# Start-up of the mixer: input scaling, sum of squares for the first norm, and the first gate projections

A Trainium2 kernel in Tile, reviewed for correctness before it was run.

## The reference

~~~python
import math
import jax, jax.numpy as jnp
from jax import lax
import numpy as np
D_MODEL = 2048
BATCH = 1
SEQ = 256
DEPTH = 1
N_META = 16
GRID_W = 64
ROPE_THETA = 10000.0
EPS = 1e-6
RET_HEADS = 8
RET_DK = 64
RET_DV = 128
RET_CHUNK = 128
DIFF_HEADS = 4
DIFF_DH = 128
DIFF_DV = 2 * DIFF_DH
Q_BLOCK = 128
NA_HEADS = 16
NA_DH = 64
NA_WIN_R = 8
NA_WIN_C = 16
RET_OUT_W = RET_HEADS * RET_DV
DIFF_OUT_W = DIFF_HEADS * DIFF_DV
NA_OUT_W = NA_HEADS * NA_DH
D_FF = 5504
CONV_W = 3
IN_SIZES = (
    RET_HEADS * RET_DK, RET_HEADS * RET_DK, RET_HEADS * RET_DV, RET_HEADS * RET_DV,
    2 * DIFF_HEADS * DIFF_DH, 2 * DIFF_HEADS * DIFF_DH, DIFF_HEADS * DIFF_DV,
    NA_HEADS * NA_DH, NA_HEADS * NA_DH, NA_HEADS * NA_DH,
    3 * D_MODEL,
)
IN_WIDTH = sum(IN_SIZES)
kernel_name = "hybrid_retention_diffattn_natten_encoder"
f32 = jnp.float32
def rms_norm(x, g):
    xf = x.astype(f32)
    y = xf * lax.rsqrt(jnp.mean(xf * xf, axis=-1, keepdims=True) + EPS)
    return (y * g.astype(f32)).astype(x.dtype)
def rope(x, pos):
    d = x.shape[-1]
    inv = jnp.power(ROPE_THETA, -jnp.arange(0, d, 2, dtype=f32) / d)
    ang = pos.astype(f32)[:, None] * inv[None, :]
    cos, sin = jnp.cos(ang), jnp.sin(ang)
    xf = x.astype(f32)
    x1, x2 = xf[..., : d // 2], xf[..., d // 2:]
    return jnp.concatenate([x1 * cos - x2 * sin, x1 * sin + x2 * cos], axis=-1).astype(x.dtype)
def to_heads(t, n):
    b, l, w = t.shape
    return t.reshape(b, l, n, w // n).transpose(0, 2, 1, 3)
def merge_heads(t):
    b, h, l, d = t.shape
    return t.transpose(0, 2, 1, 3).reshape(b, l, h * d)
def retention_scan(q, k, v, log_gamma, strict):
    b, h, lp, dk = q.shape
    dv = v.shape[-1]
    c = RET_CHUNK
    nc = lp // c
    qc = q.reshape(b, h, nc, c, dk)
    kc = k.reshape(b, h, nc, c, dk)
    vc = v.reshape(b, h, nc, c, dv)
    idx = jnp.arange(c, dtype=f32)
    diff = idx[:, None] - idx[None, :]
    keep = (diff > 0) if strict else (diff >= 0)
    lg = log_gamma[:, None, None]
    dmat = jnp.where(keep[None], jnp.exp(jnp.where(keep, diff, 0.0)[None] * lg), 0.0)
    s = jnp.einsum('bhncd,bhnsd->bhncs', qc, kc) * dmat[None, :, None].astype(q.dtype)
    o_intra = jnp.einsum('bhncs,bhnse->bhnce', s, vc)
    k_dec = jnp.exp((c - 1 - idx)[None, :] * log_gamma[:, None]).astype(q.dtype)
    kv = jnp.einsum('bhncd,bhnce->nbhde', kc * k_dec[None, :, None, :, None], vc).astype(f32)
    chunk_dec = jnp.exp(c * log_gamma)[None, :, None, None]
    def step(state, kv_n):
        return state * chunk_dec + kv_n, state
    _, prev = lax.scan(step, jnp.zeros((b, h, dk, dv), f32), kv)
    q_dec = jnp.exp((idx + 1)[None, :] * log_gamma[:, None]).astype(q.dtype)
    o_inter = jnp.einsum('bhncd,nbhde->bhnce', qc * q_dec[None, :, None, :, None], prev.astype(q.dtype))
    return (o_intra + o_inter).reshape(b, h, lp, dv)
def retention_branch(q, k, v, g, pos, log2_dec_f, log2_dec_b, out_gain):
    q = rope(to_heads(q, RET_HEADS), pos)
    k = rope(to_heads(k, RET_HEADS), pos) * (RET_DK ** -0.5)
    v = to_heads(v, RET_HEADS)
    L = q.shape[2]
    P = (-L) % RET_CHUNK
    lg_f = jnp.log1p(-jnp.exp2(-log2_dec_f.astype(f32)))
    lg_b = jnp.log1p(-jnp.exp2(-log2_dec_b.astype(f32)))
    pad_front = lambda t: jnp.pad(t, ((0, 0), (0, 0), (P, 0), (0, 0)))
    pad_back = lambda t: jnp.pad(t, ((0, 0), (0, 0), (0, P), (0, 0)))
    flip = lambda t: jnp.flip(t, axis=2)
    o_f = retention_scan(pad_front(q), pad_front(k), pad_front(v), lg_f, False)[:, :, P:]
    o_b = flip(retention_scan(pad_back(flip(q)), pad_back(flip(k)), pad_back(flip(v)), lg_b, True)[:, :, :L])
    o = rms_norm(o_f + o_b, out_gain.reshape(RET_HEADS, 1, RET_DV))
    return merge_heads(o) * jax.nn.silu(g)
def diff_branch(q, k, v, pos, q_gain, k_gain, lam_vecs, out_gain, lambda_init):
    b, L, _ = q.shape
    q = q.reshape(b, L, DIFF_HEADS, 2, DIFF_DH).transpose(0, 2, 3, 1, 4)
    k = k.reshape(b, L, DIFF_HEADS, 2, DIFF_DH).transpose(0, 2, 3, 1, 4)
    v = to_heads(v, DIFF_HEADS)
    q = rope(rms_norm(q, q_gain), pos)
    k = rope(rms_norm(k, k_gain), pos)
    lv = lam_vecs.astype(f32)
    lam = jnp.exp(jnp.sum(lv[0] * lv[1])) - jnp.exp(jnp.sum(lv[2] * lv[3])) + lambda_init
    scale = DIFF_DH ** -0.5
    P = (-L) % Q_BLOCK
    nb = (L + P) // Q_BLOCK
    qp = jnp.pad(q, ((0, 0), (0, 0), (0, 0), (0, P), (0, 0)))
    qb = qp.reshape(b, DIFF_HEADS, 2, nb, Q_BLOCK, DIFF_DH).transpose(3, 0, 1, 2, 4, 5)
    def block(qblk):
        s = jnp.einsum('bhiqd,bhikd->bhiqk', qblk, k).astype(f32) * scale
        p = jax.nn.softmax(s, axis=-1)
        a = p[:, :, 0] - lam * p[:, :, 1]
        return jnp.einsum('bhqk,bhke->bhqe', a.astype(v.dtype), v)
    o = lax.map(block, qb)
    o = o.transpose(1, 2, 0, 3, 4).reshape(b, DIFF_HEADS, nb * Q_BLOCK, DIFF_DV)[:, :, :L]
    o = rms_norm(o, out_gain) * (1.0 - lambda_init)
    return merge_heads(o)
def na_branch(q, k, v, q_gain, k_gain, rpb):
    q = rms_norm(to_heads(q, NA_HEADS), q_gain)
    k = rms_norm(to_heads(k, NA_HEADS), k_gain)
    v = to_heads(v, NA_HEADS)
    b, h, L, d = q.shape
    scale = NA_DH ** -0.5
    qm, qr = q[:, :, :N_META], q[:, :, N_META:]
    km, kr = k[:, :, :N_META], k[:, :, N_META:]
    vm, vr = v[:, :, :N_META], v[:, :, N_META:]
    S = qr.shape[2]
    rows = S // GRID_W
    wr = min(NA_WIN_R, rows)
    pm = jax.nn.softmax(jnp.einsum('bhqd,bhkd->bhqk', qm, km).astype(f32) * scale, axis=-1)
    om = jnp.einsum('bhqk,bhkd->bhqd', pm.astype(v.dtype), vm)
    qg = qr.reshape(b, h, rows, GRID_W, d)
    kg = kr.reshape(b, h, rows, GRID_W, d)
    vg = vr.reshape(b, h, rows, GRID_W, d)
    col = jnp.arange(GRID_W)
    cstart = jnp.clip(col - NA_WIN_C // 2, 0, GRID_W - NA_WIN_C)
    col_ok = (col[None, :] >= cstart[:, None]) & (col[None, :] < cstart[:, None] + NA_WIN_C)
    dc_idx = jnp.clip(col[None, :] - col[:, None] + NA_WIN_C - 1, 0, 2 * NA_WIN_C - 2)
    rpb_c = rpb.astype(f32)[:, :, dc_idx]
    bias_c = jnp.where(col_ok[None, None], rpb_c, -1e30)
    def row_block(r):
        rs = jnp.clip(r - wr // 2, 0, rows - wr)
        q_r = lax.dynamic_index_in_dim(qg, r, axis=2, keepdims=False)
        k_b = lax.dynamic_slice_in_dim(kg, rs, wr, axis=2)
        v_b = lax.dynamic_slice_in_dim(vg, rs, wr, axis=2)
        dr_idx = rs + jnp.arange(wr) - r + NA_WIN_R - 1
        bias = jnp.take(bias_c, dr_idx, axis=1).transpose(0, 2, 1, 3)
        s_win = jnp.einsum('bhqd,bhrkd->bhqrk', q_r, k_b).astype(f32) * scale + bias[None]
        s_win = s_win.reshape(b, h, GRID_W, wr * GRID_W)
        s_meta = jnp.einsum('bhqd,bhmd->bhqm', q_r, km).astype(f32) * scale
        p = jax.nn.softmax(jnp.concatenate([s_win, s_meta], axis=-1), axis=-1).astype(v.dtype)
        nw = wr * GRID_W
        return (jnp.einsum('bhqk,bhkd->bhqd', p[..., :nw], v_b.reshape(b, h, nw, d))
                + jnp.einsum('bhqm,bhmd->bhqd', p[..., nw:], vm))
    o_rows = lax.map(row_block, jnp.arange(rows))
    o_real = o_rows.transpose(1, 2, 0, 3, 4).reshape(b, h, S, d)
    return merge_heads(jnp.concatenate([om, o_real], axis=2))
def conv_ffn(h, w_up, conv_w, conv_b, w_down):
    u = h @ w_up
    gate, val = u[..., :D_FF], u[..., D_FF:]
    gp = jnp.pad(gate, ((0, 0), (1, 1), (0, 0)))
    gate = gp[:, :-2] * conv_w[0] + gp[:, 1:-1] * conv_w[1] + gp[:, 2:] * conv_w[2] + conv_b
    return (jax.nn.silu(gate) * val) @ w_down
def setup_inputs(seed: int = 0) -> dict:
    key = jax.random.key(seed)
    ks = jax.random.split(key, 24)
    n = lambda k, shape, s: jax.random.normal(k, shape, f32) * s
    gain = lambda k, shape: 1.0 + 0.02 * jax.random.normal(k, shape, f32)
    base_dec = 5.0 + jnp.arange(RET_HEADS, dtype=f32)
    return {
        "x": n(ks[0], (BATCH, SEQ, D_MODEL), 1.0),
        "meta_tokens": n(ks[1], (N_META, D_MODEL), 1.0),
        "norm_mix": gain(ks[2], (DEPTH, D_MODEL)),
        "w_in": n(ks[3], (DEPTH, D_MODEL, IN_WIDTH), D_MODEL ** -0.5),
        "ret_log2_decay_f": base_dec[None] + 0.1 * jax.random.normal(ks[4], (DEPTH, RET_HEADS), f32),
        "ret_log2_decay_b": base_dec[None] + 0.1 * jax.random.normal(ks[5], (DEPTH, RET_HEADS), f32),
        "ret_out_gain": gain(ks[6], (DEPTH, RET_OUT_W)),
        "diff_q_gain": gain(ks[7], (DEPTH, DIFF_DH)),
        "diff_k_gain": gain(ks[8], (DEPTH, DIFF_DH)),
        "diff_lambda": n(ks[9], (DEPTH, 4, DIFF_DH), 0.1),
        "diff_out_gain": gain(ks[10], (DEPTH, DIFF_DV)),
        "na_q_gain": gain(ks[11], (DEPTH, NA_DH)),
        "na_k_gain": gain(ks[12], (DEPTH, NA_DH)),
        "na_rpb": n(ks[13], (DEPTH, NA_HEADS, 2 * NA_WIN_R - 1, 2 * NA_WIN_C - 1), 0.1),
        "w_br_ret": n(ks[14], (DEPTH, RET_OUT_W, D_MODEL), RET_OUT_W ** -0.5),
        "w_br_diff": n(ks[15], (DEPTH, DIFF_OUT_W, D_MODEL), DIFF_OUT_W ** -0.5),
        "w_br_na": n(ks[16], (DEPTH, NA_OUT_W, D_MODEL), NA_OUT_W ** -0.5),
        "w_out": n(ks[17], (DEPTH, D_MODEL, D_MODEL), D_MODEL ** -0.5),
        "norm_ffn": gain(ks[18], (DEPTH, D_MODEL)),
        "w_up": n(ks[19], (DEPTH, D_MODEL, 2 * D_FF), D_MODEL ** -0.5),
        "ffn_conv_w": n(ks[20], (DEPTH, CONV_W, D_FF), CONV_W ** -0.5),
        "ffn_conv_b": n(ks[21], (DEPTH, D_FF), 0.02),
        "w_down": n(ks[22], (DEPTH, D_FF, D_MODEL), D_FF ** -0.5),
    }
def reference(x, meta_tokens, norm_mix, w_in, ret_log2_decay_f, ret_log2_decay_b, ret_out_gain,
              diff_q_gain, diff_k_gain, diff_lambda, diff_out_gain, na_q_gain, na_k_gain, na_rpb,
              w_br_ret, w_br_diff, w_br_na, w_out, norm_ffn, w_up, ffn_conv_w, ffn_conv_b, w_down):
    b = x.shape[0]
    meta = jnp.broadcast_to(meta_tokens[None].astype(x.dtype), (b, N_META, x.shape[-1]))
    h = jnp.concatenate([meta, x], axis=1)
    L = h.shape[1]
    pos = jnp.arange(L)
    split_pts = np.cumsum(IN_SIZES)[:-1].tolist()
    for l in range(DEPTH):
        lambda_init = 0.8 - 0.6 * math.exp(-0.3 * l)
        u = rms_norm(h, norm_mix[l])
        (rq, rk, rv, rg, dq, dk, dv, nq, nk, nv, gates) = jnp.split(u @ w_in[l], split_pts, axis=-1)
        y_ret = retention_branch(rq, rk, rv, rg, pos, ret_log2_decay_f[l], ret_log2_decay_b[l], ret_out_gain[l])
        y_diff = diff_branch(dq, dk, dv, pos, diff_q_gain[l], diff_k_gain[l], diff_lambda[l],
                             diff_out_gain[l], lambda_init)
        y_na = na_branch(nq, nk, nv, na_q_gain[l], na_k_gain[l], na_rpb[l])
        g_ret, g_diff, g_na = jnp.split(jax.nn.sigmoid(gates), 3, axis=-1)
        merged = (g_ret * (y_ret @ w_br_ret[l]) + g_diff * (y_diff @ w_br_diff[l])
                  + g_na * (y_na @ w_br_na[l]))
        h = h + merged @ w_out[l]
        h = h + conv_ffn(rms_norm(h, norm_ffn[l]), w_up[l], ffn_conv_w[l], ffn_conv_b[l], w_down[l])
    return h[:, N_META:]
_drawn_inputs = setup_inputs
def setup_inputs(seed=0):
    import zlib
    import numpy as np
    out = dict(_drawn_inputs(seed))
    spreads = {}
    factors = {'norm_mix': 2.762,
     'ret_out_gain': 8.0,
     'diff_q_gain': 6.681,
     'diff_k_gain': 6.615,
     'diff_out_gain': 6.442,
     'na_q_gain': 8.0,
     'na_k_gain': 8.0,
     'na_rpb': 7.019,
     'norm_ffn': 4.193,
     'ffn_conv_b': 5.971}
    for name, (base, spread) in spreads.items():
        noise = np.random.default_rng([zlib.crc32(name.encode()), seed]).standard_normal(out[name].shape)
        drawn = base * np.exp(spread * noise) if base else spread * noise
        out[name] = __import__('jax').numpy.asarray(drawn.astype(out[name].dtype))
    for name, factor in factors.items():
        out[name] = (out[name] * factor).astype(out[name].dtype)
    return out
~~~

## The kernel before

This version passed the check below.

Parts that the change does not touch are left out, as marked.

~~~python
import numpy as np
import concourse.bass as bass
import concourse.tile as tile
from concourse import mybir
F32 = mybir.dt.float32
F32R = mybir.dt.float32r
AF = mybir.ActivationFunctionType
ALU = mybir.AluOpType
AX = mybir.AxisListType
PSUM = bass.MemoryType.PSUM
P = 128
D = 2048
KT = D // P
NM = 16
S = 256
L = NM + S
Q0 = NM - 2
NQ = L - Q0
FF = 5504
FT = FF // P
EPS = 1e-6
GW = 64
LAM0 = 0.2
PK, HB, RB = 4, 6, 5
KCH = ((NM, P), (NM + P, P), (0, NM))
V_NMIX, V_NFFN, V_CW, V_CB = 0, 16, 32, 161
V_DQG, V_DKG, V_NQG, V_NKG, V_RG, V_LAM, V_DOG, V_N = 204, 205, 206, 207, 208, 216, 220, 222
OFF = {}
# ... lines 29 to 34 left out
NWIN = _o // P
class Flow:
    def __init__(self, most=4):
        self.active, self.queue, self.units, self.most = [], [], [], most
    def start(self, gen):
        if next(gen, "end") != "end":
            self.active.append(gen)
    def tick(self):
        self.units = [g for g in self.units if next(g[1], "end") != "end"]
        self.active = [g for g in self.active if next(g, "end") != "end"]
# ... lines 45 to 51 left out
def body(tc, xT, wg0, win, wbr, wout, wup, wdn, vec, dec, rope_d, rope_r, dist, ident, nab, outT):
    nc = tc.nc
    V, A, T = nc.vector, nc.scalar, nc.tensor
    fixed = tc.tile_pool(name="fixed", bufs=1)
    wpool = tc.tile_pool(name="wts", bufs=3)
    ps = tc.tile_pool(name="ps", bufs=1, space=PSUM)
    with fixed as fx, wpool as wp, ps as pp:
# ... lines 59 to 62 left out
        flow = Flow()
        def weave(xs, ys):
            out, n = [], 0
            for i, x in enumerate(xs):
# ... lines 67 to 73 left out
        def dma_next():
            if st["dma"] < len(chunks):
                ap, nk = chunks[st["dma"]]
                raw = wp.tile([P, 8, P], F32, tag="raw", bufs=RB, name="raw")
                if st["dma"] < KT // 2:
                    k = 2 * st["dma"]
                    nc.sync.dma_start(xs[:, k:k + 2], xT[:, k:k + 2])
                if st["dma"] == 0:
                    for w0 in (0, 4):
                        nc.sync.dma_start(raw[:, w0:w0 + 4], ap[:, w0:w0 + 4])
                else:
                    nc.sync.dma_start(raw[:, :nk], ap)
                if st["dma"] == KT // 2:
                    nc.sync.dma_start(rd, rope_d)
                raws.append((raw, nk))
                st["dma"] += 1
        plan = []
        def prep_next():
            i = st["prep"]
            if i >= len(plan):
                return
            c, s, n = plan[i]
            while st["dma"] < c + RB and st["dma"] < len(chunks):
                dma_next()
            raw, _ = raws[c]
            hi = wp.tile([P, PK, P], F32R, tag="hi", bufs=HB, name="hi")
            lo = wp.tile([P, PK, P], F32R, tag="lo", bufs=HB, name="lo")
            A.copy(hi[:, :n], raw[:, s:s + n])
            V.tensor_sub(lo[:, :n], raw[:, s:s + n], hi[:, :n].bitcast(F32))
            halves.append((hi, lo, n))
            st["prep"] += 1
        def next_half():
            while st["prep"] < st["get"] + HB - 1 and st["prep"] < len(plan):
                prep_next()
            h = halves[st["get"]]
            st["get"] += 1
            return h
        def mm(out, nk, rh, rl, k0=0, first=True, last=True):
            k = 0
            while k < nk:
                hi, lo, n = next_half()
                for j in range(n):
# ... lines 116 to 120 left out
                if (k0 + k) % 8 == 0:
                    flow.tick()
        def mm_pair(out, nk, rp, k0=0, first=True, last=True):
            k = 0
            while k < nk:
                hi, lo, n = next_half()
                for j in range(n):
# ... lines 128 to 131 left out
        def pst(tag, bufs, name):
            return pp.tile([P, 512], F32, tag=tag, bufs=bufs, name=name)
# ... lines 134 to 137 left out
        vc = fx.tile([P, V_N], F32, name="vc")
        uu = fx.tile([P, KT, 2, L], F32R, tag="u", name="uu")
        uh, ul = uu[:, :, 0], uu[:, :, 1]
        idt = fx.tile([P, P], F32, name="idt")
        epst = fx.tile([P, 1], F32, name="epst")
        r1 = fx.tile([P, L], F32, tag="r", name="r1")
        nc.scalar.dma_start(vc, vec)
        V.memset(epst, EPS)
        def exp_tables():
            i = A.preload_act_table_set("natural_log_exp_and_others")
            for o in tabs["users"]:
                follow(i, o)
            tabs["load"], tabs["users"] = i, []
        tabs = {"load": None, "users": []}
        def follow(a, b):
            tc.add_manual_dep(a.ins, b.ins.name, mybir.DependencyInfo(
                mybir.DependencyClass.NoSync, mybir.DependencyReason.DATA), reason="table order")
        def lnexp(*a, **k):
            i = A.activation(*a, **k)
            follow(i, tabs["load"])
            tabs["users"].append(i)
        def other(*a, **k):
            i = A.activation(*a, **k)
            for o in tabs["users"]:
                follow(i, o)
            tabs["users"] = [i]
        def ones(name, val):
            t = fx.tile([P, P], F32, name=name)
            V.memset(t, val)
            return t
        def rsqrt(ms, eps, w, tmp):
            m, r, q = tmp(), tmp(), tmp()
            if isinstance(eps, float):
                lnexp(r[:, :w], ms, AF.Ln, bias=epst[:, 0:1])
            else:
                V.tensor_tensor(m[:, :w], ms, eps, ALU.add)
                lnexp(r[:, :w], m[:, :w], AF.Ln)
            lnexp(r[:, :w], r[:, :w], AF.Exp, scale=-0.5)
            A.activation(q[:, :w], r[:, :w], AF.Square)
            if isinstance(eps, float):
                V.scalar_tensor_tensor(m[:, :w], ms, eps, q[:, :w], op0=ALU.add, op1=ALU.mult)
            else:
                V.tensor_tensor(m[:, :w], m[:, :w], q[:, :w], ALU.mult)
            V.scalar_tensor_tensor(r[:, :w], m[:, :w], 3.0, r[:, :w], op0=ALU.subtract, op1=ALU.mult)
            return r
        attn = tc.tile_pool(name="attn", bufs=1)
        mid = tc.tile_pool(name="mid", bufs=1, side="right")
        with mid as md:
            at = attn.__enter__()
            tmp = lambda: at.tile([P, L], F32, tag="t", bufs=22, name="t")
            tmpr = lambda: at.tile([P, L], F32R, tag="t", bufs=22, name="tr")
            tri = lambda: at.tile([P, 3, NQ], F32, tag="t3", bufs=3, name="t3")
            duo = lambda: at.tile([P, 2, NQ], F32R, tag="t2", bufs=6, name="t2")
            vtile = lambda: at.tile([P, 2, P], F32R, tag="v", bufs=8, name="v")
            small = lambda w=2: at.tile([P, w], F32, tag="s%d" % w, bufs=8, name="s")
            exp_tables()
            nc.gpsimd.dma_start(idt, ident)
            o1 = ones("o1", 1.0 / P)
            warm = pst("tp", 2, "warm")
            for _ in range(14):
                T.matmul(warm[:, :P], o1, o1, start=True, stop=True)
            o2048 = ones("o2048", 1.0 / D)
            o64 = ones("o64", 0.0)
            V.memset(o64[0:64, 0:64], 1.0 / 64)
            V.memset(o64[64:128, 64:128], 1.0 / 64)
            rnd = {}
            for n, t in (("o1", o1), ("o64", o64)):
                rnd[n] = at.tile([P, P], F32R, name=n + "r")
                V.tensor_copy(rnd[n], t)
            vst = at.tile([P, 1024], F32R, name="vst")
            pbuf = at.tile([P, 3, NQ], F32R, name="pst")
            qm = at.tile([P, 8, 4], F32, name="qm")
            nc.gpsimd.memset(vst[:80].bitcast(F32), 0.0)
            nc.gpsimd.memset(pbuf[:80].bitcast(F32), 0.0)
            nc.gpsimd.memset(qm, 0.0)
            pturn = [0]
            epsq = at.tile([P, L], F32, name="epsq")
            dtab = at.tile([P, 4, L], F32, tag="rope", name="dtab")
            rd = at.tile([P, 2, L], F32, tag="nb", bufs=2, name="rd")
            rr = {}
            gns = at.tile([P, 8], F32, name="gns")
            decs = at.tile([P, 16], F32, name="decs")
            km = at.tile([P, 8, NM], F32, name="km")
            sig = md.tile([P, 8, NQ], F32, name="sig")
            xs = fx.tile([P, KT, L], F32, tag="res", name="xs")
            def scaled(k):
                g = vc[:, V_NMIX + k:V_NMIX + k + 1]
                A.activation(uh[:, k], xs[:, k], AF.Copy, scale=g)
                V.scalar_tensor_tensor(ul[:, k], xs[:, k], g, uh[:, k].bitcast(F32), op0=ALU.mult, op1=ALU.subtract)
            def start():
                for _ in range(4):
                    yield
                acc = [None, None]
                for k in range(KT):
                    q, i = tmp(), int(k % 3 == 0)
                    if i:
                        nc.gpsimd.tensor_tensor(q, xs[:, k], xs[:, k], ALU.mult)
                    else:
                        A.activation(q, xs[:, k], AF.Square)
                    if acc[i] is None:
                        acc[i] = q
                    else:
                        (nc.gpsimd if i else V).tensor_tensor(acc[i], acc[i], q, ALU.add)
                for _ in range(4):
                    yield
                ms = tpp()
                for i in range(2):
                    T.matmul(ms[:, :L], o2048, acc[i], start=i == 0, stop=i == 1)
                V.tensor_scalar(epsq, ms[:, :L], EPS, EPS, op0=ALU.add, op1=ALU.mult)
                r = rsqrt(ms[:, :L], EPS, L, tmp)
                V.tensor_scalar_mul(r1, r, -0.5)
                yield
                for i, col in enumerate((V_DQG, V_DKG)):
                    g = vc[:, col:col + 1]
                    f = P ** -0.5 if i == 0 else 1.0
                    for j in range(2):
                        V.tensor_scalar(dtab[:, 2 * i + j], rd[:, j], g, -0.5 * f, op0=ALU.mult, op1=ALU.mult)
                V.tensor_scalar_mul(gns[:, 0:1], vc[:, V_NQG:V_NQG + 1], -0.5 * 64 ** -0.5)
                V.tensor_scalar_mul(gns[:, 1:2], vc[:, V_NKG:V_NKG + 1], -0.5)
                V.tensor_scalar_mul(gns[:, 2:4], vc[:, V_DOG:V_DOG + 2], -0.5 * (1.0 - LAM0))
                yield
                lv = small()
                V.tensor_tensor(lv[:, 0:1], vc[:, V_LAM:V_LAM + 1], vc[:, V_LAM + 1:V_LAM + 2], ALU.mult)
                V.tensor_tensor(lv[:, 1:2], vc[:, V_LAM + 2:V_LAM + 3], vc[:, V_LAM + 3:V_LAM + 4], ALU.mult)
                V.tensor_scalar_mul(lv, lv, float(P))
                lp = tpp()
                T.matmul(lp[:, 0:2], o1, lv, start=True, stop=True)
                le = small()
                lnexp(le, lp[:, 0:2], AF.Exp)
                V.tensor_scalar(gns[:, 4:5], le[:, 1:2], le[:, 0:1], -LAM0, op0=ALU.subtract, op1=ALU.add)
            def decays():
                nc.sync.dma_start(decs, dec)
                n16 = lambda: at.tile([P, 16], F32, tag="n16", bufs=8, name="n16")
                y, s_, s2, acc = n16(), n16(), n16(), n16()
                lnexp(y, decs, AF.Exp, scale=-float(np.log(2.0)))
                V.tensor_scalar(s_, y, -1.0, 2.0, op0=ALU.mult, op1=ALU.add)
                V.reciprocal(s_, s_)
                V.tensor_tensor(s_, s_, y, ALU.mult)
                V.tensor_tensor(s2, s_, s_, ALU.mult)
                V.tensor_scalar(acc, s2, 1.0 / 13, 1.0 / 11, op0=ALU.mult, op1=ALU.add)
                for n in (9, 7, 5, 3, 1):
                    V.tensor_tensor(acc, acc, s2, ALU.mult)
                    V.tensor_scalar_add(acc, acc, 1.0 / n)
                V.tensor_tensor(acc, acc, s_, ALU.mult)
                V.tensor_scalar_mul(acc, acc, -2.0)
                big, lnv = n16(), n16()
                V.tensor_scalar(lnv, y, -1.0, 1.0, op0=ALU.mult, op1=ALU.add)
                lnexp(lnv, lnv, AF.Ln)
                V.tensor_scalar(big, y, 0.25, None, op0=ALU.is_gt)
                V.tensor_tensor(lnv, lnv, acc, ALU.subtract)
                V.tensor_tensor(lnv, lnv, big, ALU.mult)
                V.tensor_tensor(decs, acc, lnv, ALU.add)
                V.tensor_scalar_mul(decs[:, 8:16], decs[:, 8:16], -1.0)
            def proj(fn, name, i, cols=L):
                def run():
                    p = mmp()
                    c0 = L - cols
                    mm(p[:, :cols], KT, lambda k: uh[:, k, c0:], lambda k: ul[:, k, c0:])
                    flow.start(fn(p[:, :cols], i, c0))
                return run, [(win[OFF[name] + i], KT)]
            def norm_sums(p, lhs, c0):
                w = L - c0
                s, sh, sl = tmp(), tmpr(), tmpr()
                x = tmp()[:, :w]
                A.copy(x, p)
                A.activation(s[:, :w], p, AF.Square)
                split(sh[:, :w], sl[:, :w], s[:, :w])
                for _ in range(2):
                    yield
                ms = tpp()
                T.matmul(ms[:, :w], lhs, sh[:, :w], start=True, stop=False)
                T.matmul(ms[:, :w], lhs, sl[:, :w], start=False, stop=True)
                return x, rsqrt(ms[:, :w], epsq[:, c0:], w, tmp)
            def rotate(x, c, s, half, out):
                w = x.shape[-1]
                a, b = tmp()[:, :w], tmp()[:, :w]
                V.tensor_tensor(a, x, c, ALU.mult)
                for q in range(0, P, 2 * half):
                    lo, hi = slice(q, q + half), slice(q + half, q + 2 * half)
                    V.tensor_tensor(b[hi], x[lo], s[lo], ALU.mult)
                    V.tensor_tensor(b[lo], x[hi], s[hi], ALU.mult)
                V.tensor_tensor(out, a, b, ALU.add)
            def to_keys(p, f):
                vt = tmp()
                V.tensor_tensor(vt, p, r1, ALU.mult)
                for _ in range(2):
                    yield
                tp = tpp()
                for c, (t0, n) in enumerate(KCH):
# ... lines 327 to 329 left out
                m = tp[:NM, 2 * P:3 * P]
                A.copy(vst[0:NM, f], m)
                A.copy(vst[32:32 + NM, f], m)
                V.tensor_sub(vst[64:64 + NM, f], m, vst[0:NM, f].bitcast(F32))
                return vh, vl
            def stack_p(dst, src):
                A.copy(dst[0:NM], src)
                A.copy(dst[64:64 + NM], src)
                V.tensor_sub(dst[32:32 + NM], src, dst[0:NM].bitcast(F32))
            def next_pst():
# ... lines 340 to 347 left out
            def stack_q(o):
                w = o.shape[-1]
                a, b = tmpr()[:, :w], tmpr()[:, :w]
                A.copy(a[0:64], o[0:64])
                A.copy(b[64:128], o[64:128])
                V.tensor_sub(a[64:128], o[0:64], a[0:64].bitcast(F32))
                V.tensor_sub(b[0:64], o[64:128], b[64:128].bitcast(F32))
                return a, b
            def stack_k(o):
                a, b, lo = tmpr(), tmpr(), tmpr()
                A.copy(a[0:64], o[0:64])
                A.copy(b[64:128], o[64:128])
                A.copy(a[64:128], o[0:64])
                A.copy(b[0:64], o[64:128])
                V.tensor_sub(lo[0:64], o[0:64], a[0:64].bitcast(F32))
                V.tensor_sub(lo[64:128], o[64:128], b[64:128].bitcast(F32))
# ... lines 364 to 368 left out
            def split(dst_h, dst_l, src):
                A.copy(dst_h, src)
                V.tensor_sub(dst_l, src, dst_h.bitcast(F32))
            ys = {}
            def ytile(br, i):
                if (br, i) not in ys:
                    ys[br, i] = (md.tile([P, NQ], F32R, tag="yh", bufs=12, name="yh"),
                                 md.tile([P, NQ], F32R, tag="yl", bufs=12, name="yl"))
                return ys[br, i]
            def out_norm(s):
                sh, sl = tmpr(), tmpr()
                split(sh[:, :NQ], sl[:, :NQ], s[:, :NQ])
                for _ in range(2):
                    yield
                ms = tpp()
                T.matmul(ms[:, :NQ], rnd["o1"], sh[:, :NQ], start=True, stop=False)
                T.matmul(ms[:, :NQ], rnd["o1"], sl[:, :NQ], start=False, stop=True)
                return rsqrt(ms[:, :NQ], EPS, NQ, tmp)
            dqk = {}
            dvt = {}
            def d_qk(which):
                def gen(p, i, c0):
                    w = L - c0
                    p, r = yield from norm_sums(p, rnd["o1"], c0)
                    x, o = tmp()[:, :w], tmp()[:, :w]
                    V.tensor_tensor(x, p, r[:, :w], ALU.mult)
                    b = 0 if which == "q" else 2
                    rotate(x, dtab[:, b, c0:], dtab[:, b + 1, c0:], 64, o)
                    dqk[which, i] = o
                return gen
            def d_v(p, i, c0):
                dvt[i] = yield from to_keys(p, slice(i * P, i * P + P))
                if i % 2:
                    flow.queue.append((0, d_head(i // 2)))
            def d_head(h):
                ph, pl, pk = duo(), duo(), next_pst()
                W = NQ // 3
# ... lines 406 to 467 left out
            def n_v(p, i, c0):
                nvt[i] = yield from to_keys(p, slice(i * P, i * P + P))
                for j in range(2):
                    b = at.tile([P, 2, L], F32, tag="nb", bufs=2, name="nb")
                    nc.gpsimd.dma_start(b, nab[2 * i + j])
                    flow.queue.append((1, n_head(i, j, b)))
                if i == 7:
                    flow.queue.append((1, n_meta()))
            def n_head(pr, j, bias):
                q, (kk, kl) = nqk["q", pr][j], nqk["k", pr]
                ex = []
                for t in range(2):
                    if t:
                        yield
                    sc = scp()
                    qs = slice(2 + t * P, 2 + (t + 1) * P)
                    scores(sc[:, :L], q[:, qs], kk[j], q[:, qs], kl, j)
                    e, mx = tmp(), small()
                    V.tensor_tensor_reduce(out=e, in0=sc[:, :L], in1=bias[:, t], scale=1.0, scalar=-3.0e38,
                                           op0=ALU.add, op1=ALU.max, accum_out=mx[:, 0:1])
                    V.tensor_scalar_mul(mx[:, 1:2], mx[:, 0:1], -1.0)
                    rs = small()
# ... lines 490 to 492 left out
                    ex.append(e)
                yield
                ph, pl, pk = duo(), duo(), next_pst()
                for t in range(2):
# ... lines 497 to 501 left out
                    stack_p(pk[:, qs], tp[:NM, 2 * P:3 * P])
                    yield
                o = pvp()
                pv_product(o[:, :S], nvt[pr], slice(pr * P, pr * P + P), ph, pl, pk, S)
# ... lines 506 to 508 left out
            def n_meta():
# ... lines 510 to 513 left out
                V.tensor_copy(st_[:NM], sc[:NM, :32])
                yield
                tp = tpp()
                T.transpose(tp[:32, :NM], st_[:NM, :32], idt[:NM, :NM])
# ... lines 518 to 521 left out
                V.tensor_scalar_mul(e[:32], e[:32], mx[:32, 1:2])
                yield
                yield
                tp = tpp()
                T.transpose(tp[:NM, :32], e[:32, :NM], idt[:32, :32])
                pk = next_pst()
                stack_p(pk[:, :32], tp[:NM, :32])
                yield
                yield
                o = pvp()
                for pr in range(8):
# ... lines 533 to 543 left out
            def r_qk(which):
                def gen(p, i, c0):
                    o = tmp()[:, :L - c0]
                    b = 0 if which == "q" else 2
                    rotate(p, rr[0][:, b, c0:], rr[0][:, b + 1, c0:], 32, o)
                    rqk[which, i] = stack_q(o) if which == "q" else stack_k(o)
                    yield
                return gen
            def r_v(p, i, c0):
                rvt[i] = yield from to_keys(p, slice(i * P, i * P + P))
                flow.queue.append((2, r_head(i)))
            def r_g(p, i, c0):
                if i == 0:
                    decays()
                rgt[i] = tmp()[:, :NQ]
                V.tensor_tensor(rgt[i], p, r1[:, c0:], ALU.mult)
                if i == 7:
                    for g in range(8):
                        other(rgt[g], rgt[g], AF.Silu)
                    exp_tables()
                    dst[0] = tri()
                    nc.gpsimd.dma_start(dst[0], dist)
                    rr[0] = at.tile([P, 4, L], F32, tag="rope", name="rr")
                    nc.gpsimd.dma_start(rr[0][:, :2], rope_r)
                    for j in range(2):
                        V.tensor_tensor(rr[0][:, j], rr[0][:, j], r1, ALU.mult)
                        V.tensor_scalar_mul(rr[0][:, 2 + j], rr[0][:, j], 64 ** -0.5)
                yield
            def r_head(h):
                pr, j = h // 2, h % 2
# ... lines 574 to 578 left out
                q, (kk, kl) = rqk["q", pr][j], rqk["k", pr]
                yield
                ph, pl, pk = duo(), duo(), next_pst()
                for c, (t0, n) in enumerate(KCH):
# ... lines 583 to 586 left out
                stack_p(pk, d3[:NM, 2])
                yield
                o = pvp()
                pv_product(o[:, :NQ], rvt[h], slice(h * P, h * P + P), ph, pl, pk, NQ)
                s = tmp()
                A.activation(s[:, :NQ], o[:, :NQ], AF.Square)
                y = tmp()
                A.copy(y[:, :NQ], o[:, :NQ])
                r = yield from out_norm(s)
                V.scalar_tensor_tensor(y[:, :NQ], y[:, :NQ], vc[:, V_RG + h:V_RG + h + 1], r[:, :NQ], op0=ALU.mult, op1=ALU.mult)
                V.scalar_tensor_tensor(y[:, :NQ], y[:, :NQ], -0.5, rgt[h], op0=ALU.mult, op1=ALU.mult)
                split(*ytile(2, h), y[:, :NQ])
            mrg = {}
            def gate(br, j):
                def run():
                    g = mrg["m"] if br == 0 else sig
                    i = j if br == 0 else j % 8
                    p = mmp()
                    mm(p[:, :NQ], KT, lambda k: uh[:, k, Q0:], lambda k: ul[:, k, Q0:])
                    V.tensor_tensor(g[:, i], p[:, :NQ], r1[:, Q0:], ALU.mult)
                    n = 6 if br == 0 else 8
                    if (j - 4 * (br == 0)) % n == n - 1:
                        other(g[:, i + 1 - n:i + 1], g[:, i + 1 - n:i + 1], AF.Sigmoid)
                        exp_tables()
                return run, [(win[OFF[("gd", "gn", "gr")[br]] + j], KT)]
            def first_gates():
                n = PK
                def run():
                    ps_ = [mmp() for _ in range(n - 1)] + [scp()]
                    scaled(0)
                    for k in range(KT):
                        if k + 1 < KT:
                            scaled(k + 1)
                        hi, lo, _ = next_half()
                        a, b = uh[:, k, Q0:], ul[:, k, Q0:]
                        for j, p in enumerate(ps_):
                            T.matmul(p[:, :NQ], hi[:, j], a, start=k == 0, stop=False)
                            T.matmul(p[:, :NQ], hi[:, j], b, start=False, stop=False)
                            T.matmul(p[:, :NQ], lo[:, j], a, start=False, stop=k == KT - 1)
                        if k % 2:
                            flow.tick()
                    mrg["m"] = fx.tile([P, KT, NQ], F32, tag="res", name="merged")
                    for j, p in enumerate(ps_):
                        V.tensor_tensor(mrg["m"][:, j], p[:, :NQ], r1[:, Q0:], ALU.mult)
                    other(mrg["m"][:, :n], mrg["m"][:, :n], AF.Sigmoid)
                    exp_tables()
                return run, [(wg0[c], 8) for c in range(KT // 2)]
            def branch(br, j):
                def run():
                    if j == 0:
                        flow.drain(br)
                        if br == 2:
                            close_attention()
                    p = mmp()
                    mm(p[:, :NQ], 8, lambda k: ys[br, k][0], lambda k: ys[br, k][1])
                    m = mrg["m"][:, j]
                    if br == 0:
                        V.tensor_tensor(m, p[:, :NQ], m, ALU.mult)
                    else:
                        x = fx.tile([P, L], F32, tag="sq", bufs=2, name="x")
                        V.tensor_tensor(x[:, :NQ], p[:, :NQ], sig[:, j % 8], ALU.mult)
                        V.tensor_tensor(m, m, x[:, :NQ], ALU.add)
                    if br == 2:
                        split(mrg["h"][:, j], mrg["l"][:, j], m)
                return run, [(wbr[br, j], 8)]
            def close_attention():
                attn.__exit__(None, None, None)
                mrg["pool"] = tc.tile_pool(name="mix", bufs=1)
                mrg["mx"] = mrg["pool"].__enter__()
                mrg["h"] = mrg["mx"].tile([P, KT, NQ], F32R, name="mh")
                mrg["l"] = mrg["mx"].tile([P, KT, NQ], F32R, name="ml")
            gates = [[gate(br, j) for j in range(KT)] for br in range(3)]
            brs = [[branch(br, j) for j in range(KT)] for br in range(3)]
            dx, nx, rx = [], [], []
            for h in range(4):
                for nm, fn in (("dk", d_qk("k")), ("dq", d_qk("q")), ("dv", d_v)):
                    dx += [proj(fn, nm, i, NQ if nm == "dq" else L) for i in (2 * h, 2 * h + 1)]
            for i in range(8):
                for nm, fn in (("nk", n_qk("k")), ("nq", n_qk("q")), ("nv", n_v)):
                    nx.append(proj(fn, nm, i, NQ if nm == "nq" else L))
            rx += [proj(r_g, "rg", i, NQ) for i in range(8)]
            for i in range(4):
                rx += [proj(r_qk("k"), "rk", i), proj(r_qk("q"), "rq", i, NQ),
                       proj(r_v, "rv", 2 * i), proj(r_v, "rv", 2 * i + 1)]
            jobs = ([first_gates()] + weave(dx, gates[0][4:12]) + gates[0][12:]
                    + weave(nx[:12], brs[0])
                    + weave(nx[12:], gates[1][:3]) + gates[1][3:8]
                    + weave(rx[:18], brs[1][:8] + gates[1][8:] + brs[1][8:])
                    + weave(rx[18:], gates[2][:3]) + gates[2][3:8] + brs[2][:8] + gates[2][8:] + brs[2][8:])
            for _, srcs in jobs:
                for c in srcs:
                    wsrc(*c)
            later = []
            for j in range(KT):
                later.append((wout[j], KT))
            for f in range(FT):
                later += [(wup[f, 0], KT), (wup[f, 1], KT)]
            for j in range(KT):
                for k0 in range(0, FT, 16):
                    later.append((wdn[j, :, k0:min(FT, k0 + 16)], min(16, FT - k0)))
            for s in later:
                wsrc(*s)
            for c, (ap, nk) in enumerate(chunks):
                for s in range(0, nk, PK):
                    plan.append((c, s, min(PK, nk - s)))
            while st["prep"] < 2:
                prep_next()
            flow.start(start())
            for run, _ in jobs:
                run()
            mix, mx = mrg["pool"], mrg["mx"]
        h2 = fx.tile([P, KT, NQ], F32, tag="res", name="h2")
        gg = fx.tile([P, KT, 2, NQ], F32R, tag="u", name="gg")
        acc = None
        for j in range(KT):
            xr = mx.tile([P, L], F32, tag="x", bufs=3, name="x")
            nc.gpsimd.dma_start(xr, xT[:, j])
            p = mmp()
            mm(p[:, :NQ], KT, lambda k: mrg["h"][:, k], lambda k: mrg["l"][:, k])
            V.tensor_tensor(h2[:, j], p[:, :NQ], xr[:, Q0:], ALU.add)
            g = vc[:, V_NFFN + j:V_NFFN + j + 1]
            A.activation(gg[:, j, 0], h2[:, j], AF.Copy, scale=g)
            V.scalar_tensor_tensor(gg[:, j, 1], h2[:, j], g, gg[:, j, 0].bitcast(F32), op0=ALU.mult, op1=ALU.subtract)
            s = fx.tile([P, L], F32, tag="sq", bufs=2, name="sq")
            A.activation(s[:, :NQ], h2[:, j], AF.Square)
            if acc is not None:
                V.tensor_tensor(s[:, :NQ], s[:, :NQ], acc[:, :NQ], ALU.add)
            acc = s
        mix.__exit__(None, None, None)
        with tc.tile_pool(name="ffn", bufs=1) as fp:
            tmp = lambda: fp.tile([P, L], F32, tag="ft", bufs=8, name="ft")
            r2 = fx.tile([P, NQ], F32, tag="r", name="r2")
            ff = [None] * FT
            for f in range(FT):
                pg = mmp()
                mm(pg[:, :NQ], KT, lambda k: gg[:, k, 0], lambda k: gg[:, k, 1])
                if f == 0:
                    ms = tpp()
                    T.matmul(ms[:, :NQ], o2048, acc[:, :NQ], start=True, stop=True)
                    r = rsqrt(ms[:, :NQ], EPS, NQ, tmp)
                    V.tensor_scalar_mul(r2, r[:, :NQ], -0.5)
                gs, c = tmp(), tmp()
                V.tensor_tensor(gs[:, :NQ], pg[:, :NQ], r2, ALU.mult)
                V.memset(gs[:, NQ:NQ + 1], 0.0)
                w = [vc[:, V_CW + 43 * i + f:V_CW + 43 * i + f + 1] for i in range(3)]
                V.tensor_scalar_mul(c[:, :S], gs[:, 1:1 + S], w[0])
                V.scalar_tensor_tensor(c[:, :S], gs[:, 2:2 + S], w[1], c[:, :S], op0=ALU.mult, op1=ALU.add)
                V.scalar_tensor_tensor(c[:, :S], gs[:, 3:3 + S], w[2], c[:, :S], op0=ALU.mult, op1=ALU.add)
                other(c[:, :S], c[:, :S], AF.Silu, bias=vc[:, V_CB + f:V_CB + f + 1])
                V.tensor_tensor(c[:, :S], c[:, :S], r2[:, 2:], ALU.mult)
                pv = mmp()
                mm_pair(pv, KT, lambda k: gg[:, k, :, 2:NQ])
                V.tensor_tensor(gs[:, :S], pv[:, :S], c[:, :S], ALU.mult)
                V.tensor_tensor(c[:, :S], pv[:, S:], c[:, :S], ALU.mult)
                V.tensor_tensor(c[:, :S], gs[:, :S], c[:, :S], ALU.add)
                ff[f] = fp.tile([P, 2, S], F32R, name="ff%d" % f)
                A.copy(ff[f][:, 0], c[:, :S])
                V.tensor_sub(ff[f][:, 1], c[:, :S], ff[f][:, 0].bitcast(F32))
            for j in range(KT):
                p = mmp()
                for k0 in range(0, FT, 16):
                    n = min(16, FT - k0)
                    mm_pair(p, n, lambda k: ff[k], k0=k0, first=k0 == 0, last=k0 + n == FT)
                o = tmp()
                V.tensor_tensor(o[:, :S], p[:, :S], h2[:, j, 2:], ALU.add)
                V.tensor_tensor(o[:, :S], p[:, S:], o[:, :S], ALU.add)
                nc.scalar.dma_start(outT[:, j], o[:, :S])
def _tables():
    f = np.float32
    def rope(d):
        inv = np.power(10000.0, -np.arange(0, d, 2, dtype=np.float64) / d).astype(f)
        ang = (np.arange(L, dtype=f)[:, None] * inv[None, :]).astype(np.float64)
        c, s = np.cos(ang).T.astype(f), np.sin(ang).T.astype(f)
        reps = P // d
        return np.stack([np.tile(np.concatenate([c, c]), (reps, 1)),
                         np.tile(np.concatenate([s, -s]), (reps, 1))], axis=1)
    dist = np.zeros((P, 3, NQ), f)
    for c, (t0, n) in enumerate(KCH):
        dist[:n, c] = (Q0 + np.arange(NQ))[None, :] - (t0 + np.arange(n))[:, None]
    return rope(128), rope(64), dist, np.eye(P, dtype=f)
def _bias(rpb):
    col = np.arange(GW)
    cst = np.clip(col - 8, 0, GW - 16)
    ok = (col[None, :] >= cst[:, None]) & (col[None, :] < cst[:, None] + 16)
    dc = np.clip(col[None, :] - col[:, None] + 15, 0, 30)
    out = np.full((16, 2, 2, GW, 4, GW), -1e30, np.float32)
    for t in range(2):
# ... lines 774 to 784 left out
def kernel(**inputs):
# ... lines 786 to 796 left out
    vec = np.concatenate([
        _cols(x["norm_mix"][0]), _cols(x["norm_ffn"][0]),
        _cols(cw[0]), _cols(cw[1]), _cols(cw[2]), _cols(x["ffn_conv_b"][0]),
        x["diff_q_gain"][0][:, None], x["diff_k_gain"][0][:, None],
        np.tile(x["na_q_gain"][0], 2)[:, None], np.tile(x["na_k_gain"][0], 2)[:, None],
        _cols(x["ret_out_gain"][0]), x["diff_lambda"][0].T, _cols(x["diff_out_gain"][0]),
    ], axis=1)
    dec = np.broadcast_to(np.concatenate([x["ret_log2_decay_f"][0], x["ret_log2_decay_b"][0]])[None], (P, 16))
    rope_d, rope_r, dist, ident = _tables()
    arrays = {
# ... lines 807 to 812 left out
    args = [nc.dram_tensor(k, v.shape, F32, kind="ExternalInput").ap() for k, v in arrays.items()]
    args.append(nc.dram_tensor("outT", (P, KT, S), F32, kind="ExternalOutput").ap())
# ... lines 815 to 817 left out
    got = r.results[0]["outT"]
    return np.ascontiguousarray(got.transpose(2, 1, 0).reshape(S, D))[None]
~~~

## The change

The change folds the squaring and accumulation of the input into `scaled(k)`, so each slice of `xs` is scaled and squared in one pass while the first gate matmuls stream. The first four gate tiles are evacuated raw from PSUM, so their banks are freed without waiting for the norm. `start()` now begins once `first_gates` has finished; it computes `r1`, multiplies it into the four stored gate tiles and applies their sigmoid. The separate priming of the weight pipeline before the job list is dropped, leaving `next_half()` to bring in weights on demand.

~~~diff
--- before.py
+++ after.py
@@ -223,31 +223,31 @@
             def scaled(k):
                 g = vc[:, V_NMIX + k:V_NMIX + k + 1]
                 A.activation(uh[:, k], xs[:, k], AF.Copy, scale=g)
                 V.scalar_tensor_tensor(ul[:, k], xs[:, k], g, uh[:, k].bitcast(F32), op0=ALU.mult, op1=ALU.subtract)
+                q, i = tmp(), int(k % 3 == 0)
+                if i:
+                    nc.gpsimd.tensor_tensor(q, xs[:, k], xs[:, k], ALU.mult)
+                else:
+                    A.activation(q, xs[:, k], AF.Square)
+                if acc[i] is None:
+                    acc[i] = q
+                else:
+                    (nc.gpsimd if i else V).tensor_tensor(acc[i], acc[i], q, ALU.add)
+            acc = [None, None]
             def start():
-                for _ in range(4):
-                    yield
-                acc = [None, None]
-                for k in range(KT):
-                    q, i = tmp(), int(k % 3 == 0)
-                    if i:
-                        nc.gpsimd.tensor_tensor(q, xs[:, k], xs[:, k], ALU.mult)
-                    else:
-                        A.activation(q, xs[:, k], AF.Square)
-                    if acc[i] is None:
-                        acc[i] = q
-                    else:
-                        (nc.gpsimd if i else V).tensor_tensor(acc[i], acc[i], q, ALU.add)
-                for _ in range(4):
-                    yield
+                yield
                 ms = tpp()
                 for i in range(2):
                     T.matmul(ms[:, :L], o2048, acc[i], start=i == 0, stop=i == 1)
                 V.tensor_scalar(epsq, ms[:, :L], EPS, EPS, op0=ALU.add, op1=ALU.mult)
                 r = rsqrt(ms[:, :L], EPS, L, tmp)
                 V.tensor_scalar_mul(r1, r, -0.5)
-                yield
+                for j in range(PK):
+                    V.tensor_tensor(mrg["m"][:, j], mrg["m"][:, j], r1[:, Q0:], ALU.mult)
+                yield
+                other(mrg["m"][:, :PK], mrg["m"][:, :PK], AF.Sigmoid)
+                exp_tables()
                 for i, col in enumerate((V_DQG, V_DKG)):
                     g = vc[:, col:col + 1]
                     f = P ** -0.5 if i == 0 else 1.0
                     for j in range(2):
@@ -622,15 +622,12 @@
                         for j, p in enumerate(ps_):
                             T.matmul(p[:, :NQ], hi[:, j], a, start=k == 0, stop=False)
                             T.matmul(p[:, :NQ], hi[:, j], b, start=False, stop=False)
                             T.matmul(p[:, :NQ], lo[:, j], a, start=False, stop=k == KT - 1)
-                        if k % 2:
-                            flow.tick()
                     mrg["m"] = fx.tile([P, KT, NQ], F32, tag="res", name="merged")
                     for j, p in enumerate(ps_):
-                        V.tensor_tensor(mrg["m"][:, j], p[:, :NQ], r1[:, Q0:], ALU.mult)
-                    other(mrg["m"][:, :n], mrg["m"][:, :n], AF.Sigmoid)
-                    exp_tables()
+                        (A.copy if j % 2 else V.tensor_copy)(mrg["m"][:, j], p[:, :NQ])
+                    flow.start(start())
                 return run, [(wg0[c], 8) for c in range(KT // 2)]
             def branch(br, j):
                 def run():
                     if j == 0:
@@ -688,11 +685,8 @@
                 wsrc(*s)
             for c, (ap, nk) in enumerate(chunks):
                 for s in range(0, nk, PK):
                     plan.append((c, s, min(PK, nk - s)))
-            while st["prep"] < 2:
-                prep_next()
-            flow.start(start())
             for run, _ in jobs:
                 run()
             mix, mx = mrg["pool"], mrg["mx"]
         h2 = fx.tile([P, KT, NQ], F32, tag="res", name="h2")
~~~

## The check

The check is the build for the chip, then a run in the instruction-level simulator with its race detector on. The run must end, and the outputs must be finite and agree with the reference within bounds. The ways it can end:

A. it passes
B. a data race: two accesses to the same memory (SBUF, PSUM or DRAM) that nothing orders, a PSUM bank conflict among them
C. a semaphore race: a wait that different increments can meet, or an increment or clear that is not ordered with a wait and can change what the wait sees
D. deadlock or hang: instructions wait on each other for ever, whether the build finds the cycle, the simulator stops, or the run times out
E. NaN or inf turns up in an output or on the way
F. wrong values: finite, but they differ from the reference by more than the check allows
G. a read of memory that was never written or still holds another tile's data, or an access out of bounds
H. the build refuses the kernel: no space, an operand or instruction that the hardware rules do not allow, or a check of the builder such as low-precision accumulation
I. the chip stops the program with an error

## The review, before the run

**`xs`: writer and first readers (riskiest).** The only writer shown is `dma_next`: `nc.sync.dma_start(xs[:, k:k + 2], xT[:, k:k + 2])`, issued for its first eight chunks. `dma_next` is reached only through `prep_next`, which is reached through `next_half` and, before the change, through `while st["prep"] < 2: prep_next()`.

In the old version, `prep_next` for plan entry 0 (c = 0) ran `while st["dma"] < c + RB`. That issued five chunks and so loaded `xs[:, 0:10]` before any job ran.

The change deletes that loop, and `first_gates` is the first job. Its `run` allocates four PSUM tiles and calls `scaled(0)`. At k = 0 it then calls `scaled(1)`, and only after that `hi, lo, _ = next_half()`. So these accesses are traced while `st["dma"]` is still 0:

- `A.activation(uh[:, 0], xs[:, 0], AF.Copy, scale=g)`
- `V.scalar_tensor_tensor(ul[:, 0], xs[:, 0], ...)`
- `nc.gpsimd.tensor_tensor(q, xs[:, 0], xs[:, 0], ALU.mult)`
- the three matching reads of `xs[:, 1]`, with an ACT `Square` in place of the gpsimd product

Dependencies follow program order. The load of `xs[:, 0:2]` comes later, so it is ordered after these reads as an overwrite, and nothing makes the reads wait for it. At that point `xs` has had no write and therefore no slot.

From k = 1 on the order is right. The first `next_half` preps five halves (c up to 2), which raises `st["dma"]` to 7 and loads `xs[:, 0:14]`. By the call with `get` = 2, c = 3 and all eight pairs are loaded. The hole is exactly slices 0 and 1.

The omitted lines before `dma_next` hold the end of `weave` and probably `wsrc`. A load issued from `wsrc` would close the hole, but the explicit priming loop in the old code suggests there is none.

**`acc`.** `scaled` and `start` share a list in `body`. Only subscripts are assigned inside `scaled`, so there is no local-name error. `decays` has its own `acc`. The later `acc = None` in `body` comes long after `start` has used the list. Safe.

**Tag "t", 22 slots.** `scaled` takes one tile per slice. Two accumulators stay alive and the others are released once added. Safe.

**Tag "res", one slot.** `mrg["m"]` replaces `xs` after all sixteen `scaled` calls. `start` no longer reads `xs`. Safe.

**PSUM.** The four gate accumulators (three `mmp`, one `scp`) are each copied out once, by ACT or DVE. All three matmuls per k keep the same start and stop flags. `ms` uses a `tpp` tile after the first yield. Tile orders the bank accesses. Safe.

**`r1` and `epsq`.** `flow.start(start())` runs only to the first `yield`. The next job is a 16-slice projection, which ticks twice inside `mm`. The first tick writes `epsq` and `r1` and scales the four gate tiles. The second issues the sigmoid, `dtab` and `gns[:, 0:4]`. `norm_sums` and `gate(0, 4)` read their inputs afterwards. Safe.

**`rd`.** It loads with chunk 8, which `first_gates` reaches through prefetch (prep runs to about 20, so c is about 9). `dtab` reads it later. Safe.

**Activation tables.** The sigmoid goes through `other`, after the Ln and Exp of `rsqrt`. `exp_tables()` follows it before the lambda Exp. Safe.

**Numerics.** The gate value is still p times `r1`, then sigmoid; the multiply merely happens from SBUF. The sum of squares keeps the same split between gpsimd and ACT/DVE.

**Least trusted place:** `scaled(0)` at the head of `first_gates`, now that the priming loop is gone. A read of an unwritten tile should be refused as such. It could also surface as NaN from the fill, as a builder error, or as a scheduling cycle between the read and the write that allocates the slot.

Chances: A 6%, B 2%, C 1%, D 8%, E 11%, F 2%, G 60%, H 9%, I 1%.

Forecast: G

## The result

The version read memory that it had not written, or went out of bounds.

~~~text
RuntimeError: Attempt to read data for sbuf tensor xs_119 (id: 26) accessed memory that's uninitialized
~~~

## The repair

A later version passed the same check. Against the failing version:

~~~diff
--- before.py
+++ after.py
@@ -607,18 +607,20 @@
                     n = 6 if br == 0 else 8
                     if (j - 4 * (br == 0)) % n == n - 1:
                         other(g[:, i + 1 - n:i + 1], g[:, i + 1 - n:i + 1], AF.Sigmoid)
                         exp_tables()
                 return run, [(win[OFF[("gd", "gn", "gr")[br]] + j], KT)]
             def first_gates():
                 n = PK
                 def run():
                     ps_ = [mmp() for _ in range(n - 1)] + [scp()]
+                    while st["prep"] < 2:
+                        prep_next()
                     scaled(0)
                     for k in range(KT):
                         if k + 1 < KT:
                             scaled(k + 1)
                         hi, lo, _ = next_half()
                         a, b = uh[:, k, Q0:], ul[:, k, Q0:]
                         for j, p in enumerate(ps_):
                             T.matmul(p[:, :NQ], hi[:, j], a, start=k == 0, stop=False)
                             T.matmul(p[:, :NQ], hi[:, j], b, start=False, stop=False)
~~~

## Why

**The fault.** The change deletes these lines from `body`:

`while st["prep"] < 2:`
`    prep_next()`

They looked like a head start for the weight halves. They were also what first loaded `xs`. In the printed code `xs` is written by one line, `nc.sync.dma_start(xs[:, k:k + 2], xT[:, k:k + 2])` in `dma_next`. `dma_next` is called from `prep_next`, and with the loop gone the printed code calls `prep_next` only from `next_half`.

**The order before the change.** `prep_next` for the first plan entry has c = 0 and runs `while st["dma"] < c + RB`. With `RB` = 5 that is five calls of `dma_next`, each carrying two slices, so `xs[:, 0:10]` was loaded before the first job.

**The order after the change.** `first_gates` is the first job. Its `run` calls `scaled(0)`, then at k = 0 calls `scaled(1)`, and only then reaches `hi, lo, _ = next_half()`. Both `scaled` calls are emitted while `st["dma"]` is 0. Each reads its slice of `xs` on ACT and DVE. Slice 0 is also squared on gpsimd, and slice 1 on ACT.

A tracked dependency follows the order in which the code emits accesses. A read emitted before any write of its bytes has no producer to wait for. The load of `xs[:, 0:2]` comes later and counts as an overwrite that must follow the reads. The simulator therefore meets reads of bytes never written, which gives "Attempt to read data for sbuf tensor xs_119 (id: 26) accessed memory that's uninitialized".

**The hole is slices 0 and 1 only.** At k = 0, `next_half` preps while `st["prep"] < st["get"] + HB - 1`; `st["get"]` is 0 and `HB` is 6, so that is five entries. Each `wg0` chunk has eight columns and so two entries of `PK` = 4. The fifth entry has c = 2, so `st["dma"]` rises to 7 and slices 0 to 13 are loaded. `scaled(2)` follows at k = 1. At k = 2 the seventh entry has c = 3, `st["dma"]` reaches 8, and all sixteen slices are in. They are first needed from slice 14 at k = 13.

**The repair.** It puts the same loop inside `first_gates`, before `scaled(0)`. Its first `prep_next` again issues five chunks and writes `xs[:, 0:10]`. The second entry also has c = 0 and adds none. The reads of slices 0 and 1 now follow their loads in emitted order and wait for them.

This cures the fault. The reads get the real input, and nothing is zero-filled to satisfy the checker. The two lines are the whole difference, and that version passed. The rest of the change stayed as it was and passed with it: squaring inside `scaled`, raw evacuation of the gate tiles, and the later `flow.start(start())`.

**Not settled.** The message names the tensor but not the instruction. Whether the read on ACT, DVE or gpsimd was caught first is unknown, and so is which of the two slices it touched. The lines of `wsrc` are left out; the failure and the repair together show that they did not load these slices in time.

## On a chip

Very likely harmful: by the emitted order the scaling and squaring of slices 0 and 1 run before their load, so they would take whatever bytes lay in SBUF, and every projection and the sum of squares that contract over those slices would be wrong or non-finite. This rests on the code alone; no chip run and no statement of what unwritten SBUF holds is shown.

## The review in hindsight

The review named the cause and chose G. The deciding step was to list the single writer of `xs`, follow its callers from `dma_next` to `prep_next` to `next_half`, and see that "these accesses are traced while `st["dma"]` is still 0". It then bounded the damage by counting: "The hole is exactly slices 0 and 1", which agrees with a repair that only moves the first load ahead of `scaled(0)`.

It kept open that `wsrc`, left out of the page, might issue a load. It judged this unlikely because the old code primed explicitly, and the run bore that out.

It also listed NaN from the fill, a scheduling cycle and a builder error as other ways the same fault might surface. The check reported none of these; it refused the read.

## What to carry to other kernels

When a change deletes a warm-up or prefetch loop, list everything that loop issued, including loads for tensors other than the one it is named after. Then find where the first such load is now emitted and compare that with the first read, in emitted order. Automatic dependency tracking makes a read wait for a write only if the write is emitted first; a load emitted later becomes an overwrite that follows the read. In a loop that computes one step ahead of a lazy fetch, check the calls before and in the first trip separately, because later trips can be covered by the prefetch depth.
